# A change to a kernel

A Trainium2 kernel in Tile. Each change is traced through the code before it is run; then its result is given, and at the end why.

## The inputs

From the reference program:

~~~python
D_MODEL = 1024
BATCH = 1
SEQ = 128
DEPTH = 1
DEC_BATCH = 1
DEC_SEQ = 2048
PAST_LEN = 128
GRID_W = 64
MIX_WIDTH = D_MODEL
A_WIDTH = MIX_WIDTH // 2
B_WIDTH = MIX_WIDTH - A_WIDTH
HEAD_DIM = 64
A_HEADS = A_WIDTH // HEAD_DIM
DECAY_LORA = 64
ICLR_LORA = 64
IN_WIDTH = 4 * A_WIDTH + 4 * B_WIDTH
IN_SPLITS = tuple(int(s) for s in np.cumsum([A_WIDTH] * 4 + [B_WIDTH] * 3))
NORM_EPS = 1e-6
GN_EPS = 64e-5
kernel_name = "bidir_rwkv7_shortconv_hybrid_dit_step"
_drawn_inputs = setup_inputs
def setup_inputs(seed: int = 0) -> dict:
    key = jax.random.key(seed)
    ks = jax.random.split(key, 32)
    f32 = jnp.float32
    L = DEPTH
    def nrm(k, shape, s):
        return jax.random.normal(k, shape, f32) * s
    return {
        "x_prompt": nrm(ks[0], (BATCH, SEQ, D_MODEL), 1.0),
        "x_sample": nrm(ks[1], (DEC_BATCH, DEC_SEQ, D_MODEL), 1.0),
        "c": nrm(ks[2], (DEC_BATCH, D_MODEL), 1.0),
        "state_wkv": nrm(ks[3], (DEC_BATCH, DEPTH, 2, A_HEADS, HEAD_DIM, HEAD_DIM), 0.5),
        "c_ctx": nrm(ks[4], (D_MODEL,), 1.0),
        "w_ada": nrm(ks[5], (L, D_MODEL, 3 * D_MODEL), 0.5 * D_MODEL ** -0.5),
        "b_ada": nrm(ks[6], (L, 3 * D_MODEL), 0.02),
        "norm_g": 1.0 + nrm(ks[7], (L, D_MODEL), 0.02),
        "w_in": nrm(ks[8], (L, D_MODEL, IN_WIDTH), D_MODEL ** -0.5),
        "shift_mu": jax.random.uniform(ks[9], (L, 3, A_WIDTH), f32),
        "decay_w0": jax.random.uniform(ks[10], (L, 2, A_WIDTH), f32, -4.0, 1.0),
        "decay_down": nrm(ks[11], (L, 2, D_MODEL, DECAY_LORA), D_MODEL ** -0.5),
        "decay_up": nrm(ks[12], (L, 2, DECAY_LORA, A_WIDTH), 0.5 * DECAY_LORA ** -0.5),
        "iclr_bias": nrm(ks[13], (L, 2, A_WIDTH), 0.5),
        "iclr_down": nrm(ks[14], (L, 2, D_MODEL, ICLR_LORA), D_MODEL ** -0.5),
        "iclr_up": nrm(ks[15], (L, 2, ICLR_LORA, A_WIDTH), 0.5 * ICLR_LORA ** -0.5),
        "kk_scale": 0.85 + nrm(ks[16], (L, A_WIDTH), 0.05),
        "ka_scale": 1.0 + nrm(ks[17], (L, A_WIDTH), 0.05),
        "bonus_rk": nrm(ks[18], (L, A_WIDTH), 0.1),
        "gn_w": 1.0 + nrm(ks[19], (L, A_WIDTH), 0.02),
        "gn_b": nrm(ks[20], (L, A_WIDTH), 0.02),
        "conv_w": nrm(ks[21], (L, 3, B_WIDTH), 3.0 ** -0.5),
        "w_out": nrm(ks[22], (L, MIX_WIDTH, D_MODEL), MIX_WIDTH ** -0.5),
        "final_g": 1.0 + nrm(ks[23], (D_MODEL,), 0.02),
    }
def setup_inputs(seed=0):
    import zlib
    import numpy as np
    out = dict(_drawn_inputs(seed))
    spreads = {}
    factors = {'state_wkv': 8.0, 'gn_w': 8.0, 'gn_b': 8.0, 'final_g': 2.904}
    for name, (base, spread) in spreads.items():
        noise = np.random.default_rng([zlib.crc32(name.encode()), seed]).standard_normal(out[name].shape)
        drawn = base * np.exp(spread * noise) if base else spread * noise
        out[name] = __import__('jax').numpy.asarray(drawn.astype(out[name].dtype))
    for name, factor in factors.items():
        out[name] = (out[name] * factor).astype(out[name].dtype)
    return out
~~~

## The kernel

This version passes the check below. Parts that the changes do not touch are left out, as marked.

~~~python
import numpy as np
from contextlib import ExitStack
import concourse.bass as bass
from concourse import mybir
from concourse.masks import make_identity
F32 = mybir.dt.float32
F32R = mybir.dt.float32r
BF16 = mybir.dt.bfloat16
AF = mybir.ActivationFunctionType
ALU = mybir.AluOpType
PSUM = bass.MemoryType.PSUM
DRAM = bass.MemoryType.DRAM
NT = 2176
NCTX = 128
BLK = [(0, 384), (384, 384), (768, 384), (1152, 384), (1536, 384), (1920, 256)]
THIRD = [(0, 1), (2, 3), (4, 5)]
DEC = 0.6065306597126334
V_MU, V_W0, V_IB, V_KK, V_KA, V_RK, V_GW, V_GB, V_CW, V_NG, V_BSH, V_BSC, V_C, V_CC = (
    0, 12, 20, 28, 32, 36, 40, 44, 48, 60, 68, 76, 84, 92)
NV = 100
D_MU1, D_MUH, D_W0H, D_IBH, D_KA2, D_RKQ, D_GWH, D_GBH, D_CWH = 0, 12, 24, 32, 40, 44, 48, 52, 56
ND = 68
OPS = dict(al0=0, rh0=1, ka0=2, be0=3, be1=0, ka1=1, rh1=2, al1=3)
class Ctx:
    pass
class Pool:
    def __init__(self, K, name, side, bufs=1, space=None):
        kw = dict(space=space) if space else {}
        self.cm = K.tc.tile_pool(name=name, bufs=bufs, side=side, reuse_waits="tile", **kw)
        self.tile = self.cm.__enter__().tile
    def close(self):
        self.cm.__exit__(None, None, None)
def phase1(K):
    nc, tc, A, S = K.nc, K.tc, K.A, K.S
    V, G, P, T = nc.vector, nc.gpsimd, nc.scalar, nc.tensor
# ... lines 36 to 44 left out
    idt = cp.tile([128, 128], F32, name="idt")
    make_identity(nc, idt)
    vec = cp.tile([128, NV], F32, name="vec")
    nc.sync.dma_start(vec[:], A["vec"])
    ones = ta_.tile([128, 128], F32, tag="upraw", name="ones", bufs=1)
    nc.sync.dma_start(ones[:], A["cst"][:, 0:128])
    onr = cp.tile([128, 128], F32R, name="onr")
    V.tensor_copy(onr[:], ones[:])
    onf = cp.tile([128, 128], F32R, name="onf")
    V.tensor_scalar(onf[:], ones[:], 0.0, 1.0, ALU.mult, ALU.add)
    smask = ca.tile([128, 384], F32, name="smask")
    eps = cp.tile([128, 1], F32, name="eps")
    V.memset(eps[:], 1e-6)
    nln2 = cp.tile([128, 1], F32, name="nln2")
    V.memset(nln2[:], -0.6931471805599453)
    dv = cp.tile([128, ND], F32, name="dv")
    def ts(o, i, s1, s2=None, o0=ALU.mult, o1=ALU.add, eng=V):
        if s2 is None:
            eng.tensor_scalar(o, i, s1, None, o0)
        else:
            eng.tensor_scalar(o, i, s1, s2, o0, o1)
# ... lines 66 to 73 left out
    def vcol(i):
        return vec[:, i:i + 1]
    def dcol(i):
        return dv[:, i:i + 1]
    def load_up():
        raw = ta_.tile([128, 2, 2, 512], F32, tag="x", name="upraw", bufs=1)
        for h in range(2):
            nc.sync.dma_start(raw[h * 64:h * 64 + 64], A["wup"].rearrange("n (d p) c -> p n d c", d=2))
        parts = ca.tile([128, 6, 512], F32R, tag="upx", name="ups")
        hi, lo = parts[:, 0:4].rearrange("p (n d) c -> p n d c", d=2), parts[:, 4:6]
        for n in range(2):
            V.tensor_copy(hi[:, n], raw[:, n])
            for d in range(2):
                r = slice(d * 64, d * 64 + 64)
                V.tensor_tensor(lo[r, n], raw[r, n, d], hi[r, n, d].bitcast(F32), ALU.subtract)
                up[n, d] = (hi[:, n, d], lo[:, n])
    def load_w(cb):
        raw = wp.tile([128, 8, 128], F32, tag="wr", name=f"wr{cb}_{K.u()}", bufs=2)
        nc.sync.dma_start(raw[:], A["win"][cb])
        w = wp.tile([128, 2, 8, 128], F32R, tag="w", name=f"w{cb}_{K.u()}", bufs=4)
        P.copy(w[:, 0], raw[:])
        G.tensor_tensor(w[:, 1], raw[:], w[:, 0].bitcast(F32), ALU.subtract)
        return w
    def make_h(j, x):
        t0, n = BLK[j]
        xt, rt = x
        hh = (hr if j in (0, 3) else hl).tile([128, 2, 8, 384], F32R, tag="h", name=f"h{j}")
# ... lines 101 to 112 left out
    def dense(w, hh, n, nm):
        ps = pmm.tile([128, 384], F32, tag="mm", name=f"mm{nm}_{K.u()}")
        products(ps, w, hh, n, range(8))
        return ps
    def products(ps, w, hh, n, ks):
        for k in ks:
            T.matmul(ps[:, :n], w[:, 0, k], hh[:, 0, k, :n], start=k == 0, stop=False)
            T.matmul(ps[:, :n], w[:, 0, k], hh[:, 1, k, :n], start=False, stop=False)
            T.matmul(ps[:, :n], w[:, 1, k], hh[:, 0, k, :n], start=False, stop=k == 7)
    sc = cp.tile([128, 8, 2], F32, name="silu_c")
    th = tp.tile([128, 8, 2], F32, tag="silth", name="silth")
# ... lines 124 to 128 left out
    def load_x(j, pool=ta_, tag="x"):
        t0, n = BLK[j]
        xt = pool.tile([128, 8, 384], F32, tag=tag, name=f"x{j}")
        nc.sync.dma_start(xt[:, :, :n], A["xt"].rearrange("(k p) t -> p k t", p=128)[:, :, t0:t0 + n])
        return xt
    scp = cp.tile([128, 8, 32], F32, name="scp")
    G.memset(scp[:], 0.0)
    V.tensor_copy(scp[:, :, 0:2], sc[:])
    sel = cp.tile([128, 2], F32, name="sel")
    nc.sync.dma_start(sel[:], A["cst"][:, 512:514])
    def mod_rows(ps, wt, ks):
        for i, k in enumerate(ks):
            q = 32 * (k % 4)
            T.matmul(ps[q:q + 32, :], scp[:, k, :], wt[:, i, :], start=k < 4, stop=k >= 4)
    def parts_of(t_, n, nm, eng):
        hi = ta_.tile([128, 384], F32R, tag="hsh", name=f"hsh{nm}", bufs=1)
        lo = ta_.tile([128, 384], F32R, tag="hsl", name=f"hsl{nm}", bufs=1)
        P.copy(hi[:, :n], t_[:, :n])
        eng.tensor_tensor(lo[:, :n], t_[:, :n], hi[:, :n].bitcast(F32), ALU.subtract)
        return hi, lo
    def part_sum(o, t_, n, nm, eng=G):
        hi, lo = parts_of(t_, n, nm, eng)
        ps = pax.tile([128, 384], F32, tag="ax", name=f"ps{nm}")
        T.matmul(ps[:, :n], o[:], hi[:, :n], start=True, stop=False)
        T.matmul(ps[:, :n], o[:], lo[:, :n], start=False, stop=True)
        return ps
    def norm(j, xt, eng=G):
        t0, n = BLK[j]
        acc = ta_.tile([128, 384], F32, tag="sq", name=f"ssq{j}", bufs=1)
        P.activation(acc[:, :n], xt[:, 0, :n], AF.Square)
        for k in range(1, 8):
            sq = ta_.tile([128, 384], F32, tag="t", name=f"sqx{j}_{k}", bufs=2)
# ... lines 161 to 163 left out
        rt = ta_.tile([128, 384], F32, tag="kk", name=f"rt{j}", bufs=1)
# ... lines 165 to 168 left out
    hsl = [hr.tile([128, 8, 512], F32, tag="h", name="wadas0")]
    hsl += [hl.tile([128, 12, 512], F32, tag="h", name=f"wadas{i}") for i in range(1, 3)]
# ... lines 171 to 174 left out
    def first_products(ws, ks):
        n = BLK[0][1]
        if ks[0] == 0:
            psf.extend(pmm.tile([128, 384], F32, tag="mm", name=f"mmf{i}_{K.u()}") for i in range(len(ws)))
        for ps, w in zip(psf[-len(ws):], ws):
            products(ps, w, hs[0], n, ks)
    psm = {}
    for i, b in enumerate((0, 2, 1, 3)):
        pr = pmm.tile([128, 512], F32, tag="mm", name=f"psrow{b}")
# ... lines 184 to 194 left out
        rows = ta_.tile([128, 512], F32, tag="upraw", name=f"modrow{b}", bufs=1)
        V.tensor_copy(rows[:], pr[:])
        hf = b % 2
        if hf not in psm:
            psm[hf] = pax.tile([128, 8, 2], F32, tag="ax", name=f"psmod{hf}")
        for cb in range(4):
            T.matmul(psm[hf][:, b // 2 * 4 + cb, :], rows[:, cb * 128:(cb + 1) * 128], sel[:], start=True, stop=True)
        if b >= 2:
            gs = cp.tile([128, 4, 2], F32, name=f"gs{hf}")
            sh = cp.tile([128, 4, 2], F32, name=f"sh{hf}")
# ... lines 205 to 207 left out
            V.scalar_tensor_tensor(gs[:], gs[:], 1.0, ad(V_NG), ALU.add, ALU.mult)
            gsh.append((gs, sh))
        if i == 0:
            xb[0] = norm(0, x0, V)
# ... lines 212 to 219 left out
    NRAW = 3
    rawl = [cp.tile([128, 6, 66], F32, name=f"rawl{i}") for i in range(NRAW)]
    rawc = [cp.tile([128, 130], F32, name=f"rawc{i}") for i in range(1)]
# ... lines 223 to 228 left out
    NPP = 1
    pp = [[ca.tile([128, 6, 65], F32, name=f"pp{d}_{i}") for i in range(NPP)] for d in range(2)]
# ... lines 231 to 233 left out
    carry = cp.tile([128, 2, 3, 64], F32, name="vcarry")
    cnt = dict(raw=0, rawc=0, pp=0)
    def rot(lst, key):
        i = cnt[key]
        cnt[key] = i + 1
        return lst[i % len(lst)]
    def lat_off(j):
        return 128 if j == 0 else 0
    def shifted(ps, j, mi, g, nm, bufs=2):
        t0, n = BLK[j]
        lo = lat_off(j)
        R = (n - lo) // 64
        rp = rot(rawl, "raw")
        P.copy(rp[:, :R, 1:65], ps[:, lo:n].rearrange("p (r c) -> p r c", c=64))
        q1 = tp.tile([128, 384], F32, tag="q1", name=f"q1{nm}_{K.u()}", bufs=2)
        P.activation(q1[:, :n], ps[:, :n], AF.Identity, scale=dcol(D_MU1 + mi * 4 + g))
        s = tp.tile([128, 384], F32, tag="sh", name=f"sh{nm}_{K.u()}", bufs=2)
# ... lines 251 to 255 left out
        o = ta_.tile([128, 384], F32, tag=f"o{nm}", name=f"o{nm}_{K.u()}", bufs=bufs)
        V.scalar_tensor_tensor(o[:, :n], s[:, :n], dcol(D_MUH + mi * 4 + g), q1[:, :n], ALU.mult, ALU.add)
        return o
    def spill(name, g, j, t_, nm):
        t0, n = BLK[j]
        dst = S[f"ops{name[2]}"][OPS[name]] if name in OPS else S[name]
        nc.sync.dma_start(dst[g * 128:(g + 1) * 128, t0:t0 + n], t_[:, :n])
    def groupA(g, j, ws, hh, lw, pre):
        t0, n = BLK[j]
        nch = n // 64
        tl = lambda tag, b=1: (tp if tag == "sg" else ta_).tile([128, 384], F32, tag=tag, name=f"{tag}_{g}_{j}_{K.u()}", bufs=b)
# ... lines 267 to 281 left out
        for d in range(2):
            rows = slice(d * 64, d * 64 + 64)
            cs = slice(g * 128, g * 128 + 128)
            def lup(which):
                ps = pmm.tile([128, 384], F32, tag="mm", name=f"up{which}_{K.u()}")
                hi, lo = up[which, d]
                x = lw[which * 2 + d]
                T.matmul(ps[:, :n], hi[:, cs], x[:, :n], start=True, stop=False)
                T.matmul(ps[:, :n], lo[rows, cs], x[rows, :n], start=False, stop=True)
                return ps
# ... lines 292 to 324 left out
            spill(f"be{d}", g, j, be, "be")
            kds.append(kd)
        bs = kds[0]
        V.tensor_tensor(bs[:, :n], kds[0][:, :n], kds[1][:, :n], ALU.add)
# ... lines 329 to 331 left out
        psv = pax.tile([128, 3, 128], F32, tag="ax", name=f"psv{g}_{j}")
        for i in range(n // 128):
            T.transpose(psv[:, i, :], vS[:, i * 128:(i + 1) * 128], idt[:])
        vt = ta_.tile([128, 3, 128], F32, tag="vt", name=f"vt{g}_{j}", bufs=1)
# ... lines 336 to 340 left out
        mn = ta_.tile([128, 3, 2], F32, tag="vmean", name=f"vmean{g}_{j}", bufs=1)
# ... lines 342 to 354 left out
    def groupB(g, j, ws, hh):
        t0, n = BLK[j]
        lo = lat_off(j)
        R = (n - lo) // 64
        tl = lambda tag, b=1: tp.tile([128, 384], F32, tag=tag, name=f"{tag}_{g}_{j}_{K.u()}", bufs=b)
# ... lines 360 to 373 left out
        else:
            pv = tp.tile([128, 8, 64], F32, tag="pv", name=f"pv{g}_{j}", bufs=1)
# ... lines 376 to 397 left out
        bsv = tp.tile([128, 7, 64], F32, tag="bsv", name=f"bsv{g}_{j}", bufs=1)
# ... lines 399 to 416 left out
        ov = tp.tile([128, 7, 64], F32, tag="ob", name=f"ov{g}_{j}", bufs=1)
# ... lines 418 to 430 left out
    def gate_rows():
        for b in range(2):
            pr = pmm.tile([128, 512], F32, tag="mm", name=f"psgr{b}")
            for k2 in range(4):
                wt = wp.tile([128, 2, 512], F32, tag="wr", name=f"wgate{b}{k2}", bufs=2)
# ... lines 436 to 438 left out
            rows = ta_.tile([128, 512], F32, tag="upraw", name=f"gaterow{b}", bufs=1)
            P.copy(rows[:], pr[:])
            pg = pmm.tile([2, 512], F32, tag="mm", name=f"psgate{b}")
            T.matmul(pg[:], sel[:], rows[:], start=True, stop=True)
            gr = ta_.tile([2, 512], F32, tag="upraw", name=f"gate{b}", bufs=1)
# ... lines 444 to 446 left out
    up = {}
    def run(gen):
        for _ in gen:
            pass
    def lora_down(j, wd, wi, pre):
        n = BLK[j][1]
        nm = j % 2
        lw = [ta_.tile([128, 384], F32R, tag=f"lw{i}_{nm}", name=f"lw{i}_{j}") for i in range(4)]
        for which, (w, fn) in enumerate(((wd, AF.Tanh), (wi, AF.Copy))):
            ps = pre[which] if pre else dense(w, hs[j], n, f"l{which}")
            f = ta_.tile([128, 384], F32, tag="sq", name=f"lf{which}_{j}", bufs=1)
# ... lines 458 to 464 left out
    for t3, js in enumerate(THIRD):
# ... lines 466 to 468 left out
        for j in js:
            if j not in hs:
                if t3 == 0:
                    pre[0] = psf[2:]
                    ws = ws0 + [load_w(cb) for cb in (8, 12)]
                    nc.sync.dma_start(smask[:], A["cst"][:, 128:512])
                run(make_h(j, xb[j]))
            lws[j] = lora_down(j, wd, wi, psf[:2] if j == 0 else None)
        if t3 == 0:
            load_up()
        for g in range(4):
            if t3 or g:
                ws = [load_w(cb + g) for cb in (4, 0, 8, 12)]
            for j in js:
                groupA(g, j, ws, hs[j], lws[j], pre.pop(j, None))
        early = gate_rows() if t3 == 0 else iter(())
        if t3 == 2:
# ... lines 486 to 488 left out
        for g in range(4):
# ... lines 490 to 494 left out
            if g == 1 and t3 < 2:
                j, j2 = THIRD[t3 + 1]
                run(make_h(j, norm(j, load_x(j))))
                xb[j2] = norm(j2, load_x(j2))
        for _ in early:
# ... lines 500 to 522 left out
        cst[np.arange(128) // 32 % 2 == s, 514 + s] = 1
    cst[:, 128:512] = (np.arange(384) % 64 != 0).astype(np.float32)
    return dict(x=x, xt=xt, win=win, wup=wup, wada=wada, vec=vec, cst=cst)
SCR = {}
for _d in range(2):
    SCR[f"ops{_d}"] = (4, 512, NT)
    SCR[f"pc{_d}"] = (512, 34)
SCR.update(vt=(NT, 512), sg=(512, NT), q=(512, NT), mixT=(1024, NT))
NST = 17
MORD = ("F", "fG", "gD", "Q")
ON_DVE = "g"
LA = 3
ORDER = ("LbbbL", "", "U", "", "U", "", "BBB", "", "")
def phase2(K):
    nc, tc, A, S = K.nc, K.tc, K.A, K.S
    V, G, P, T = nc.vector, nc.gpsimd, nc.scalar, nc.tensor
    D = nc.sync.dma_start
    MF, MG, ME = (0, 1), (0, 1), (2, 3)
    B = Ctx()
    O = Ctx()
    def setup_first():
        O.r0 = Pool(K, "p2r0", "right")
        O.rI = Pool(K, "p2rI", "right")
        O.r1 = Pool(K, "p2r1", "right")
        O.pm = Pool(K, "p2m", "right", 2, PSUM)
        B.msk = O.r0.tile([128, 4, 128], F32, name="msk")
        B.mkg = O.r0.tile([128, 2, 128], F32, name="mkg")
        for i, j in enumerate((0, 2, 4, 5)):
            D(B.msk[:, i], A["msk"][:, j, 0:128])
        for i, j in enumerate((1, 3)):
            D(B.mkg[:, i], A["msk"][:, j, 64:192])
        B.I2 = O.r0.tile([128, 64], F32, name="I2")
        D(B.I2[:], A["i2"])
        B.idt = O.r0.tile([128, 128], F32, name="idt2")
        D(B.idt[:], A["idt"])
        B.hm = O.r0.tile([128, 2], F32, name="hm")
        D(B.hm[:], A["cst"][:, 514:516])
        B.slots = []
        for i in range(2):
            new_slot(O.r0)
        B.bd = ring(O.r1, 2, [128, 8, 128], "bd", zero)
        B.rr = ring(O.r1, 2, [128, 5, 8, 64], "rr", presetR)
    def new_slot(pool):
        i = len(B.slots)
        B.slots.append([tuple(pool.tile([128, 8, w], F32, tag=f"{n}{i}{d}", name=f"{n}{i}{d}", bufs=1) for n, w in (("F", 128), ("GA", 128), ("Q", 64))) for d in range(2)])
    def spare(i, name, dt):
        tags = ["F10", "GA10", "F11", "GA11", "F00", "F01", "GA00", "GA01"]
        if i >= 8:
            return O.rI.tile([128, 1024], dt, tag="ab", name=name, bufs=2)
        return O.r0.tile([128, 1024], dt, tag=tags[i], name=name, bufs=1)
    def setup_rest():
        O.l0 = Pool(K, "p2l0", "left")
        O.l1 = Pool(K, "p2l1", "left")
        O.p2 = Pool(K, "p2s", "left", 2, PSUM)
        O.pS = Pool(K, "p2S", "left", 2, PSUM)
        O.pY = Pool(K, "p2Y", "left", 2, PSUM)
        O.r2 = Pool(K, "p2r2", "right")
        new_slot(O.r2)
        cp = O.l0
        B.o64 = cp.tile([128, 128], F32, name="o64")
        D(B.o64[:], A["cst"][:, 0:128])
        V.tensor_scalar(B.o64[:], B.o64[:], 1.0 / 64, None, ALU.mult)
        B.o64r = cp.tile([128, 128], F32R, name="o64r")
        V.tensor_copy(B.o64r[:], B.o64[:])
        vec = cp.tile([128, 4], F32, name="vec2")
        D(vec[:], A["vec"][:, V_GW:V_GW + 4])
        B.gwh = cp.tile([128, 4], F32, name="gwh")
        V.tensor_scalar(B.gwh[:], vec[:], 0.5, None, ALU.mult)
        B.geps = cp.tile([128, 1], F32, name="geps")
        V.memset(B.geps[:], 64e-5)
        B.pc = cp.tile([128, 8, 34], F32, name="pc")
        for d in range(2):
            D(B.pc[d * 64:d * 64 + 64], S[f"pc{d}"].rearrange("(e c) n -> c e n", c=64))
        lt = ring(O.l1, 2, [128, 2, 8, 128], "stl", lambda t_: presetS(vl(t_)))
        rt = ring(O.l1, 2, [128, 2, 2, 8, 64], "str", presetS)
        B.lt, B.rt = lambda: vl(lt()), rt
        B.bu = O.l1.tile([128, 16, 32], F32, name="bu")
        B.zb = O.l1.tile([128, 2, 8, 128], F32, name="zb")
        zero(B.zb)
    def ring(pool, n, shape, name, init=None):
        l = [pool.tile(shape, F32, name=f"{name}{i}") for i in range(n)]
        if init:
            for t_ in l:
                init(t_)
        st = [0]
        def get():
            st[0] += 1
            return l[(st[0] - 1) % n]
        return get
    def copy(k, dst, src, negate=False):
        if negate:
            if k in ON_DVE:
                V.tensor_scalar(dst, src, -1.0, None, ALU.mult)
            else:
                P.activation(dst, src, AF.Copy, scale=-1.0)
        else:
            (V.tensor_copy if k in ON_DVE else P.copy)(dst, src)
    def zero(t_):
        G.memset(t_[:], 0.0)
    i2b = lambda n: B.I2[:].unsqueeze(1).broadcast_to((128, n, 64))
    def presetR(t_):
        V.tensor_copy(t_[:, 2], i2b(8))
    def vl(t_):
        return t_[:].rearrange("p h u (b t) -> p b h u t", b=2)
    def presetS(t_):
        for hd in range(2):
            V.tensor_copy(t_[0:64, 0, hd], B.I2[0:64].unsqueeze(1).broadcast_to((64, 8, 64)))
    def tl(shape, tag, b, pool=None, dt=F32):
        return (pool or O.l0).tile(shape, dt, tag=tag, name=f"{tag}_{K.u()}", bufs=b)
    stages = []
    for p in range(4):
        for b in range(4):
            stages.append([(0, [(p, 2 + 8 * b + u) for u in range(8)], b), (1, [(p, 2 + 8 * (3 - b) + u) for u in range(8)], 3 - b)])
    stages.append([(d, [(u // 2, u % 2) for u in range(8)], None) for d in range(2)])
    def load(dst, d, k, units, part):
        a, b = part.start, part.stop
        p, c0 = units[0]
        n = len(units)
        src = S[f"ops{d}"][k]
        if p == units[-1][0]:
            D(dst[part], src[p * 128 + a:p * 128 + b, c0 * 64:(c0 + n) * 64].rearrange("p (u t) -> p u t", t=64))
        else:
            src = src[p * 128:(p + n // 2) * 128, 0:128].rearrange("(g p) t -> p g t", p=128)[part]
            for u in range(2):
                D(dst[part].rearrange("p (g u) t -> p u g t", u=2)[:, u], src[:, :, u * 64:u * 64 + 64])
    def load_v(dst, units):
        if units[0][0] == units[-1][0]:
            p, c0 = units[0]
            D(dst.rearrange("t u h v -> t u (h v)"), S["vt"][c0 * 64:(c0 + 8) * 64, p * 128:(p + 1) * 128].rearrange("(u t) c -> t u c", t=64))
        else:
            for u in range(2):
                D(dst.rearrange("t (g u) h v -> t u g (h v)", u=2)[:, u], S["vt"][u * 64:u * 64 + 64, :].rearrange("t (g c) -> t g c", g=4))
    H0, H1, FULL = slice(0, 64), slice(64, 128), slice(0, 128)
    def make_bd(t_, src):
        copy("b", t_[0:64, :, 64:128], src[0:64])
        copy("c", t_[64:128, :, 0:64], src[64:128])
    def load_stk(t_, g, k, us):
        units = g.units[us]
        p, c0 = units[0]
        src = S[f"ops{g.d}"][k]
        n = 4 if p == units[-1][0] else 2
        for i in range(4 // n):
            dst = t_[0:64, 1, :, us.start + n * i:us.start + n * (i + 1)]
            x = src[(p + i) * 128:(p + i + 1) * 128, c0 * 64:(c0 + n) * 64]
            if t_ is g.rt:
                D(dst.rearrange("c h u t -> c h (u t)"), x.rearrange("(h c) t -> c h t", h=2))
            else:
                for hd in range(2):
                    D(dst[:, hd], x[hd * 64:hd * 64 + 64].rearrange("c (u t) -> c u t", t=64))
    def half(g, n):
        h = n if g.d == 0 else 1 - n
        return slice(h * 4, h * 4 + 4)
    def partL(s):
        st = Ctx()
        st.g = []
        for gi, (d, units, blk) in enumerate(stages[s]):
            g = Ctx()
            st.g.append(g)
            g.d, g.units, g.blk = d, units, blk
            g.rr = B.rr()
            if blk is None:
                for i, k in ((0, 0), (1, 1), (3, 2), (4, 3)):
                    load(g.rr[:, i], d, k, units, FULL)
            else:
                p, c0 = units[0]
                src = S[f"ops{d}"][:, p * 128:(p + 1) * 128, c0 * 64:(c0 + 8) * 64]
                for i, k in ((0, 0), (3, 2)):
                    D(g.rr[:, i:i + 2].rearrange("p k u t -> p k (u t)"), src[k:k + 2].rearrange("k p t -> p k t"))
        return st
    def partM(s, st):
        at = S["at"][s]
        for gi, g in enumerate(st.g):
            d = g.d
            rr = g.rr
            pb, qb = B.bd(), B.bd()
            make_bd(pb, rr[:, 0])
            make_bd(qb, rr[:, 4])
            g.F, g.GA, q = B.slots[s % LA][gi]
            g.Q = q[:].rearrange("p (k u) t -> p k (u t)", u=2)
            def transposes():
                pq = O.pm.tile([128, 4, 128], F32, tag="m", name=f"psQ{s}_{gi}")
                for k in range(4):
                    T.transpose(pq[:, k, :], rr[:, 4, 2 * k:2 * k + 2, :].rearrange("p u t -> p (u t)"), B.idt[:])
                copy("q", g.Q, pq[:])
            def product(h, dst, w, x, mask, nm):
                ps = O.pm.tile([128, 4, 128], F32, tag="m", name=f"ps{nm}{s}_{gi}_{h}")
                for i in range(4):
                    u = h * 4 + i
                    T.matmul(ps[:, i, :].rearrange("p (a b) -> p a b", b=64), w[:, u, :], x[:, :, u, :], start=True, stop=True)
                V.tensor_tensor(dst[:, h * 4:h * 4 + 4, :], ps[:], mask.unsqueeze(1).broadcast_to((128, 4, 128)), ALU.mult)
            def blocks():
                dg = tl([128, 8, 32], "dg", 1, O.rI)
                P.activation(dg[:], g.GA[:, :, 64:96], AF.Identity, scale=B.hm[:, 0:1])
                V.scalar_tensor_tensor(dg[:], g.GA[:, :, 96:128], B.hm[:, 1:2], dg[:], ALU.mult, ALU.add)
                nc.scalar.dma_start(at[gi * 8:gi * 8 + 8].rearrange("u s b j i -> (s b j) u i"), dg[:])
            F = lambda h: product(h, g.F, pb, rr[:, 2:4], B.msk[:, MF[d]], "F")
            GA = lambda h: product(h, g.GA, qb, rr[:, 1::-1], B.mkg[:, MG[d]], "G")
            ops = dict(Q=transposes, F=lambda: F(0), f=lambda: F(1), G=lambda: GA(0), g=lambda: GA(1), D=blocks)
            for piece in MORD:
                for c in piece:
                    ops[c]()
                yield
    def partI(s, st):
        at = S["at"][s]
        ab = tl([128, 32, 32], "ab", 2, O.rI)
        for h in range(2):
            D(ab[h * 64:h * 64 + 64].rearrange("p j i -> p (j i)"), at.rearrange("u s b j i -> (u s b) (j i)"))
        zt = tl([128, 16, 32], "zt", 2, O.rI)
        zf = zt[:].rearrange("p a b -> p (a b)")
        tmp = tl([128, 512], "ztmp", 1, O.rI)
        dg = tl([128, 16], "dgp", 1, O.rI)
        G.memset(zt[:], 0.0)
        for h in range(2):
            G.memset(zf[h * 64:(h + 1) * 64, h:512:34], 1.0)
        G.tensor_copy(dg[:], ab[:].rearrange("p j i -> p (j i)")[:, 1:1024:66])
        G.tensor_scalar(zf[0:64, 1:512:34], dg[0:64], -1.0, None, ALU.mult)
        tv = tmp[:].rearrange("p (j m) -> p j m", m=16)
        G.tensor_tensor(tv, ab[:, :, 0:32:2], dg[:].unsqueeze(1).broadcast_to((128, 32, 16)), ALU.mult)
        G.tensor_tensor(ab[:, :, 1:32:2], ab[:, :, 1:32:2], tv, ALU.subtract)
        for m in range(15):
            j, kn, n = 2 * m, m + 1, 30 - 2 * m
            tv = tmp[:, :kn * 2 * n].rearrange("p (q r i) -> p q r i", r=2, i=n)
            G.tensor_tensor(tv, ab[:, j:j + 2, j + 2:32].unsqueeze(1).broadcast_to((128, kn, 2, n)),
                            zt[:, :kn, j:j + 2].unsqueeze(3).broadcast_to((128, kn, 2, n)), ALU.mult)
            for r in range(2):
                G.tensor_tensor(zt[:, :kn, j + 2:32], zt[:, :kn, j + 2:32], tv[:, :, r], ALU.subtract)
        G.dma_start(S["zt"][s].rearrange("h u s b q i -> (h u s b) (q i)"), zf)
# ... lines 750 to 773 left out
    def partU(s, st):
        pu = O.p2.tile([128, 16, 32], F32, tag="s", name=f"psU{s}")
# ... lines 776 to 782 left out
        pw = O.p2.tile([128, 16, 32], F32, tag="s", name=f"psW{s}")
# ... lines 784 to 792 left out
    ynew = {}
    pend = []
    def partB(s, st):
        for n in range(2):
            for gi, g in enumerate(st.g):
                us = half(g, n)
                g.E.append(tl([128, 4, 2, 128], "E", 4))
                px = O.p2.tile([128, 4, 128], F32, tag="s", name=f"psX{s}_{gi}_{n}")
                for i in range(4):
                    T.matmul(px[:, i, :], B.zb[:, gi, us.start + i, :], g.F[:, us.start + i, :], start=True, stop=True)
                for hd in range(2):
                    copy("x" if hd else "y", g.fs[64:128, :, hd, us], px[64 - hd * 64:128 - hd * 64].rearrange("p u (b t) -> p b u t", b=2), True)
            yield
            for h2 in range(2):
                for gi, g in enumerate(st.g):
                    us = half(g, n)
                    k = (h2 if g.d == 0 else 1 - h2) * 2
                    pe = O.p2.tile([128, 2, 2, 128], F32, tag="s", name=f"psE{s}_{gi}_{n}{h2}")
                    for i in range(2):
                        for hd in range(2):
                            T.matmul(pe[:, i, hd, :].rearrange("p (b t) -> p b t", b=2), g.lt[:, :, hd, us.start + k + i].rearrange("p b t -> p (b t)"), g.rt[:, :, hd, us.start + k + i], start=True, stop=True)
                    V.tensor_tensor(g.E[n][:, k:k + 2].rearrange("p a b c -> p (a b) c"), pe[:].rearrange("p a b c -> p (a b) c"),
                                    B.msk[:, ME[g.d]].unsqueeze(1).broadcast_to((128, 4, 128)), ALU.mult)
                yield
    def partS(s, st, nxt):
        ys = [O.pY.tile([128, 8, 64], F32, tag="Y", name=f"psY{s}_{gi}") for gi in range(2)]
        for i in range(8):
            for gi, g in enumerate(st.g):
                d = g.d
                ctx = g.blk is None
                u = i % 4 * 2 + i // 4 if ctx else i
                u = u if d == 0 else 7 - u
                p, c = g.units[u]
                if ctx:
                    first = c == (0 if d == 0 else 1)
                    lastc = not first
                else:
                    first = c == (2 if d == 0 else 33)
                    lastc = c == (33 if d == 0 else 2)
                sv = g.sv
                n, k = (u // 4 if d == 0 else 1 - u // 4), u % 4
                if first:
                    if ctx:
                        G.memset(sv[0:64, u], 0.0)
                    else:
                        x = sv[0:64, u]
                        D(x, A["st0"][:, d, 2 * p:2 * p + 2, :])
                        mn = tl([64, 2], "mn", 2)
                        V.tensor_reduce(mn[:], x, mybir.AxisListType.X, ALU.add)
                        V.tensor_scalar(mn[:], mn[:], -1.0 / 64, None, ALU.mult)
                        V.tensor_tensor(x, x, mn[:].unsqueeze(2).broadcast_to((64, 2, 64)), ALU.add)
                if not (lastc and not ctx):
                    sp = O.pS.tile([128, 2, 64], F32, tag="S", name=f"psS{s}_{gi}_{i}")
                    r = slice(d * 64, d * 64 + 64)
                    for hd in range(2):
                        T.matmul(sp[r, hd, :], g.E[n][:, k, hd, 0:64], sv[:, u, hd, :], start=True, stop=True)
                    if ctx and lastc:
                        so = tl([64, 2, 64], "so", 2)
                        dst = so[:]
                    elif (not ctx) and i == 7:
                        dst = nxt.g[gi].sv[0:64, 0 if d == 0 else 7]
                    else:
                        dst = sv[0:64, u + (1 if d == 0 else -1)]
                    V.tensor_tensor(dst, sp[r], B.pc[r, 2 * p:2 * p + 2, c:c + 1].broadcast_to((64, 2, 64)), ALU.mult)
                    if ctx and lastc:
                        D(S["nst"][:, d, 2 * p:2 * p + 2, :], so[:])
                for hd in range(2):
                    T.matmul(ys[gi][hd * 64:(hd + 1) * 64, u, :], sv[:, u, hd, :], g.E[n][:, k, hd, 64:128], start=True, stop=True)
            yield
        for gi, g in enumerate(st.g):
            p = g.units[0][0]
            key = (p, g.blk)
            if key not in ynew:
                y = tl([128, 512], "y", 5)
                copy("o", y[:], ys[gi][:].rearrange("p a b -> p (a b)"))
                ynew[key] = y
            else:
                y = ynew.pop(key)
                V.tensor_tensor(y[:], ys[gi][:].rearrange("p a b -> p (a b)"), y[:], ALU.add)
                pend.append(finish(p, g.blk, y))
    def finish(p, blk, y):
        t0 = NCTX + 512 * blk if blk is not None else 0
        sg = tl([128, 512], "sg", 1)
        if blk is None:
            parts = [(pp_, slice(pp_ * 128, pp_ * 128 + 128)) for pp_ in range(4)]
        else:
            parts = [(p, slice(0, 512))]
        def fetch(nm, t_):
            if blk is None:
                D(t_[:].rearrange("p (g t) -> p g t", t=128), S[nm][:, 0:128].rearrange("(g p) t -> p g t", p=128))
            else:
                D(t_[:], S[nm][p * 128:(p + 1) * 128, t0:t0 + 512])
        fetch("sg", sg)
        if blk is None:
            pmn = O.p2.tile([128, 512], F32, tag="s", name=f"psmean{K.u()}")
            T.matmul(pmn[:], B.o64[:], y[:], start=True, stop=True)
            V.tensor_tensor(y[:], y[:], pmn[:], ALU.subtract)
        w = tl([128, 512], "w", 1)
        P.activation(w[:], y[:], AF.Square)
        wh = tl([128, 512], "wh", 1, dt=F32R)
        wl = tl([128, 512], "wl", 1, dt=F32R)
        copy("w", wh[:], w[:])
        V.tensor_tensor(wl[:], w[:], wh[:].bitcast(F32), ALU.subtract)
        yield
        pvr = O.p2.tile([128, 512], F32, tag="s", name=f"psvar{K.u()}")
        T.matmul(pvr[:], B.o64r[:], wh[:], start=True, stop=False)
        T.matmul(pvr[:], B.o64r[:], wl[:], start=False, stop=True)
        P.activation(w[:], pvr[:], AF.Sqrt, bias=B.geps[:])
        for c4 in range(4):
            V.reciprocal(w[:, c4 * 128:c4 * 128 + 128], w[:, c4 * 128:c4 * 128 + 128])
            yield
        V.tensor_tensor(y[:], y[:], w[:], ALU.mult)
        q = tl([128, 512], "w", 1)
        fetch("q", q)
        for g_, cs in parts:
            V.scalar_tensor_tensor(y[:, cs], y[:, cs], B.gwh[:, g_:g_ + 1], sg[:, cs], ALU.mult, ALU.mult)
        yield
        V.tensor_tensor(y[:], y[:], q[:], ALU.add)
        if blk is None:
            D(S["mixT"][0:512, 0:128].rearrange("(g p) t -> p g t", p=128), y[:].rearrange("p (g t) -> p g t", t=128))
        else:
            D(S["mixT"][p * 128:(p + 1) * 128, t0:t0 + 512], y[:])
        yield
    sts = {}
    def first(s):
        sts[s] = partL(s)
        yield from partM(s, sts[s])
        partI(s, sts[s])
    def early():
        setup_first()
        for s in range(2):
            yield from first(s)
    def main():
        setup_rest()
        run = lambda gen: [None for _ in gen]
        W = partW(0, sts[0])
        next(W)
        run(first(2))
        sts[LA] = partL(LA)
        run(partU(0, sts[0]))
        bb = partB(0, sts[0])
        next(W)
        for _ in range(3):
            next(bb)
        tail = iter(())
        for s in range(NST):
            st = sts.pop(s)
            more = s + 1 < NST
            W = partW(s + 1, sts[s + 1]) if more else iter(())
            uu = partU(s + 1, sts[s + 1]) if more else iter(())
            own, bb = bb, partB(s + 1, sts[s + 1]) if more else iter(())
            gens = dict(L=W, b=own, U=uu, B=bb)
            def emit(k):
                for c in ORDER[k]:
                    next(gens[c], None)
            if s < NST - 1:
                emit(0)
            else:
                run(own)
            if s == NST - 3:
                O.pm.close()
                O.r2.close()
                O.r1.close()
                K.weights()
                tail = K.ahead()
            if s == NST - 1:
                O.l1.close()
                run(tail)
                tail = K.tail()
            m = partM(s + LA, sts[s + LA]) if s + LA < NST else iter(())
            todo = [pend.pop(0) for _ in range(len(pend) if s > NST - 4 else min(1, len(pend)))]
            for i, _ in enumerate(partS(s, st, sts.get(s + 1))):
                next(m, None)
                next(tail, None)
                if s < NST - 1:
                    emit(i + 1)
                for f in todo[:1] if s < NST - 3 else todo:
                    next(f, None)
            for f in todo:
                run(f)
            run(m)
            if s + LA + 1 < NST:
                sts[s + LA + 1] = partL(s + LA + 1)
            if s + LA < NST:
                partI(s + LA, sts[s + LA])
        for f in pend:
            for _ in f:
                pass
        for p in (O.pY, O.pS, O.p2):
            p.close()
        K.rest(tail)
        for p in (O.l0, O.rI, O.r0):
            p.close()
    K.early, K.main, K.spare = early, main, spare
def layout2(I):
    f = lambda n: np.asarray(I[n], np.float32)
    st0 = np.ascontiguousarray(f("state_wkv")[0, 0].transpose(3, 0, 1, 2))
    r = np.arange(64)
    one = np.ones((64, 64), np.float32)
    m = np.ones((128, 6, 192), np.float32)
    row, col = r[:, None], r[None, :]
    for i, c in enumerate([col < row, col >= row, col <= row, col > row]):
        b = np.concatenate([one, c.astype(np.float32)], 1)
        m[:64, i, :128], m[64:, i, :128] = b, b
    for i, c in ((4, col >= row), (5, col <= row)):
        m[:64, i] = 1
        m[64:, i, :128] = np.concatenate([one, c.astype(np.float32)], 1)
    i2 = np.concatenate([np.eye(64, dtype=np.float32)] * 2, 0)
    return dict(st0=st0, msk=m, i2=i2, idt=np.eye(128, dtype=np.float32))
SCR2 = dict(at=(NST, 16, 2, 2, 32, 32), zt=(NST, 2, 16, 2, 2, 16, 32), nst=(64, 2, 8, 64))
def phase3(K):
    nc, tc, A, S = K.nc, K.tc, K.A, K.S
    V, G, P, T = nc.vector, nc.gpsimd, nc.scalar, nc.tensor
    D = nc.sync.dma_start
    O = Ctx()
    wk = {}
    CONV, ATT = (4, 5, 6, 7), (0, 1, 2, 3)
    TILES = [5 + i for i in range(12)] + [1, 2, 3, 4, 0]
    AHEAD = TILES[:3]
    z0 = {}
    def load_k(k, hi, lo, eng):
        raw = O.r.tile([128, 1024], F32, tag="raw", name=f"woraw{k}", bufs=1)
        D(raw[:], A["wout"][k * 128:(k + 1) * 128, :])
        P.copy(hi[:], raw[:])
        eng.tensor_tensor(lo[:], raw[:], hi[:].bitcast(F32), ALU.subtract)
        wk[k] = (hi, lo)
    def load_m(pool, i, ks, b):
        t0 = i * 128
        a = "c" if ks is CONV else "a"
        mx = pool.tile([128, 4, 128], F32, tag=f"mx{a}", name=f"mx{a}{i}", bufs=1)
        D(mx[:], S["mixT"].rearrange("(k p) t -> p k t", p=128)[:, ks[0]:ks[0] + 4, t0:t0 + 128])
        mh = pool.tile([128, 4, 128], F32R, tag=f"mh{a}", name=f"mh{a}{i}", bufs=b)
        ml = pool.tile([128, 4, 128], F32R, tag=f"ml{a}", name=f"ml{a}{i}", bufs=b)
        P.copy(mh[:], mx[:])
        V.tensor_tensor(ml[:], mx[:], mh[:].bitcast(F32), ALU.subtract)
        return mh, ml
    def products(ps, ms, cs, ks, start, stop):
        mh, ml = ms
        for n, k in enumerate(ks):
            hi, lo = wk[k]
            T.matmul(ps[:], mh[:, n], hi[:, cs], start=start and n == 0, stop=False)
            T.matmul(ps[:], mh[:, n], lo[:, cs], start=False, stop=False)
            T.matmul(ps[:], ml[:, n], hi[:, cs], start=False, stop=stop and n == 3)
    HALF = [slice(0, 512), slice(512, 1024)]
    def weights():
        O.r = Pool(K, "p3r", "right")
        O.pr = Pool(K, "p3pr", "right", 2, PSUM)
        O.pu = O.pr
        for k in CONV:
            load_k(k, *[O.r.tile([128, 1024], F32R, name=f"wo{a}{k}") for a in "hl"], V)
        z0[AHEAD[0]] = O.r.tile([128, 1024], F32, name="z0_0")
    def ahead():
        for i in AHEAD:
            ms = load_m(O.r, i, CONV, 1)
            if i not in z0:
                z0[i] = K.spare(5 + len(z0), f"z0_{i}", F32)
            for h in range(2):
                ps = O.pr.tile([128, 512], F32, tag="u", name=f"psa{i}_{h}")
                products(ps, ms, HALF[h], CONV, True, True)
                P.copy(z0[i][:, HALF[h]], ps[:])
                yield
    def tail():
        O.l = Pool(K, "p3l", "left")
        for k in ATT:
            load_k(k, *[K.spare((8, 9, 4, 5, 0, 1, 2, 3)[k * 2 + n], f"wo{a}{k}", F32R) for n, a in enumerate("hl")], G)
        gb = O.l.tile([128, 2, 1024], F32, name="gb")
        for s in range(2):
            D(gb[:, s], S["gate"][s:s + 1, :].broadcast_to((128, 1024)))
        fg = O.l.tile([128, 1024], F32, name="fg")
        D(fg[:], A["fg"].broadcast_to((128, 1024)))
        eps = O.l.tile([128, 1], F32, name="eps3")
        V.memset(eps[:], 1e-6)
        yield
        def tl(shape, tag, i, dt=F32, b=2):
            return O.l.tile(shape, dt, tag=tag, name=f"{tag}{i}", bufs=b)
        for i in TILES:
            t0 = i * 128
            mc = load_m(O.r, i, CONV, 1) if i not in z0 else None
            ma = load_m(O.l, i, ATT, 2)
            xt = tl([128, 1024], "x3", i)
            D(xt[:], A["x"][t0:t0 + 128, :])
            z = tl([128, 1024], "z", i)
            s = 1 if i == 0 else 0
            ss = tl([128, 2], "ss", i)
            sq = tl([128, 512], "sq", i, b=1)
            last = i == TILES[-1]
            for n, cs in enumerate(HALF):
                ps = O.pu.tile([128, 512], F32, tag="u", name=f"psu{i}_{cs.start}")
                if mc:
                    products(ps, mc, cs, CONV, True, False)
                products(ps, ma, cs, ATT, not mc, True)
                if mc:
                    V.tensor_tensor(z[:, cs], ps[:], gb[:, s, cs], ALU.mult)
                else:
                    V.tensor_tensor(z[:, cs], ps[:], z0[i][:, cs], ALU.add)
                    V.tensor_tensor(z[:, cs], z[:, cs], gb[:, s, cs], ALU.mult)
                (V if last else G).tensor_tensor(z[:, cs], z[:, cs], xt[:, cs], ALU.add)
                P.activation(sq[:], z[:, cs], AF.Square, accum_out=ss[:, n:n + 1])
            V.tensor_tensor(ss[:, 0:1], ss[:, 0:1], ss[:, 1:2], ALU.add)
            P.activation(ss[:, 0:1], ss[:, 0:1], AF.Sqrt, bias=eps[:], scale=1.0 / 1024)
            V.reciprocal(ss[:, 0:1], ss[:, 0:1])
            for cs in HALF if last else [slice(0, 1024)]:
                V.scalar_tensor_tensor(z[:, cs], z[:, cs], ss[:, 0:1], fg[:, cs], ALU.mult, ALU.mult)
                D(S["y"][t0:t0 + 128, cs], z[:, cs])
            yield
    def rest(gen):
        O.pl = Pool(K, "p3pl", "left", 6, PSUM)
        O.pu = O.pl
        for _ in gen:
            pass
        for p in (O.pl, O.pr, O.l, O.r):
            p.close()
    K.weights, K.ahead, K.tail, K.rest = weights, ahead, tail, rest
def layout3(I):
    f = lambda n: np.asarray(I[n], np.float32)
    return dict(wout=np.ascontiguousarray(f("w_out")[0]), bgate=np.ascontiguousarray(f("b_ada")[:, 2048:]),
                fg=np.ascontiguousarray(f("final_g")[None]))
def build(nc, tc, A, outs):
    K = Ctx()
    K.nc, K.tc, K.A = nc, tc, A
    n = [0]
    def u():
        n[0] += 1
        return n[0]
    K.u = u
    K.S = dict(outs)
    for name, shape in {**SCR, **SCR2, "gate": (2, 1024)}.items():
        if name not in K.S:
            K.S[name] = tc.dram_tile(list(shape), F32, name=f"scr_{name}")[:]
    phase3(K)
    phase2(K)
    phase1(K)
    K.main()
def kernel(**inputs):
    import concourse.bacc as _bacc
    import concourse.tile as _tile
    from concourse.bass_utils import run_bass_kernel_spmd as _run
    L = {**layout(inputs), **layout2(inputs), **layout3(inputs)}
    nc = _bacc.Bacc("TRN2", target_bir_lowering=False, num_devices=1)
    arrays = {f"in_{k}": v for k, v in L.items()}
    A = {k: nc.dram_tensor(f"in_{k}", v.shape, F32, kind="ExternalInput").ap() for k, v in L.items()}
    outs = {"y": nc.dram_tensor("out_y", (NT, 1024), F32, kind="ExternalOutput").ap(),
            "nst": nc.dram_tensor("out_nst", (64, 2, 8, 64), F32, kind="ExternalOutput").ap()}
    with _tile.TileContext(nc, schedule_with_timeline_sim=True) as tc:
        build(nc, tc, A, outs)
    r = _run(nc, [arrays], core_ids=[0]).results[0]
    y, s = r["out_y"], r["out_nst"]
    return (y[None, :NCTX].copy(), y[None, NCTX:].copy(), np.ascontiguousarray(s.transpose(1, 2, 3, 0))[None, None])
~~~

## The check

Each version is built for the chip and then run in the instruction-level simulator with its race detector on. The run must end, and the outputs must be finite and agree with the reference within bounds. A version can fail by a data race, a semaphore race, a deadlock, NaN or inf, wrong values, a read of memory that it has not written, or a refusal by the build. The simulator fills memory that was never written with NaN and refuses most reads of bytes that still belong to an earlier tile. Tile gives a tile its slot at its first write; tiles of one tag take their slots in the order in which the code first writes them, while other ready work may be reordered; a deadlock over slots is found when the kernel is built.

## Change 1, to the kernel above

~~~diff
--- before.py
+++ after.py
@@ -633,7 +633,7 @@
     for p in range(4):
         for b in range(4):
             stages.append([(0, [(p, 2 + 8 * b + u) for u in range(8)], b), (1, [(p, 2 + 8 * (3 - b) + u) for u in range(8)], 3 - b)])
-    stages.append([(d, [(u // 2, u % 2) for u in range(8)], None) for d in range(2)])
+    stages.insert(0, [(d, [(u // 2, u % 2) for u in range(8)], None) for d in range(2)])
     def load(dst, d, k, units, part):
         a, b = part.start, part.stop
         p, c0 = units[0]
@@ -912,8 +912,10 @@
             D(S["mixT"][0:512, 0:128].rearrange("(g p) t -> p g t", p=128), y[:].rearrange("p (g t) -> p g t", t=128))
         else:
             D(S["mixT"][p * 128:(p + 1) * 128, t0:t0 + 512], y[:])
+        K.mixed[blk] = K.mixed.get(blk, 0) + 1
         yield
     sts = {}
+    K.mixed = {}
     def first(s):
         sts[s] = partL(s)
         yield from partM(s, sts[s])
@@ -949,6 +951,7 @@
                 emit(0)
             else:
                 run(own)
+            todo = [pend.pop(0) for _ in range(len(pend) if s > NST - 4 else min(1, len(pend)))]
             if s == NST - 3:
                 O.pm.close()
                 O.r2.close()
@@ -959,8 +962,9 @@
                 O.l1.close()
                 run(tail)
                 tail = K.tail()
+                for f in todo:
+                    run(f)
             m = partM(s + LA, sts[s + LA]) if s + LA < NST else iter(())
-            todo = [pend.pop(0) for _ in range(len(pend) if s > NST - 4 else min(1, len(pend)))]
             for i, _ in enumerate(partS(s, st, sts.get(s + 1))):
                 next(m, None)
                 next(tail, None)
@@ -1007,7 +1011,7 @@
     O = Ctx()
     wk = {}
     CONV, ATT = (4, 5, 6, 7), (0, 1, 2, 3)
-    TILES = [5 + i for i in range(12)] + [1, 2, 3, 4, 0]
+    TILES = [0] + [5 + i for i in range(12)] + [1, 2, 3, 4]
     AHEAD = TILES[:3]
     z0 = {}
     def load_k(k, hi, lo, eng):
@@ -1068,6 +1072,7 @@
         for i in TILES:
             t0 = i * 128
             mc = load_m(O.r, i, CONV, 1) if i not in z0 else None
+            assert K.mixed[(i - 1) // 4 if i else None] == (4 if i else 1)
             ma = load_m(O.l, i, ATT, 2)
             xt = tl([128, 1024], "x3", i)
             D(xt[:], A["x"][t0:t0 + 128, :])
~~~

### Trace

1. Hunks in order.
   - `stages.insert(0, ...)`: the context stage moves from index 16 to 0, and the latent stages become 1..16. This touches which units use the slots `s % LA`, `S["at"][s]`, `S["zt"][s]`, the `sv` carry and the `y` slots.
   - `K.mixed[blk] = ...` and `K.mixed = {}`: a Python counter.
   - `todo` is popped before the pool closes.
   - At s=16, `for f in todo: run(f)` comes before `partS`.
   - `TILES` starts with 0, so AHEAD is [0, 5, 6].
   - An assert on `K.mixed` precedes `load_m(O.l, i, ATT, 2)`.

2. Does the state chain survive?
   - Stage 0 is ctx. For d=0, i=0..7 gives u=0,2,4,6,1,3,5,7. For i<4, c=0, so `G.memset(sv[0:64, u], 0.0)` runs and the update goes to u+1. For i≥4, `lastc` holds and `so` goes to `nst`.
   - d=1 mirrors this with u=7..0. The `nxt` branch requires `not ctx`, so nothing is handed to stage 1.
   - Stage 1 (p=0, b=0) has c=2 for d=0 and c=33 for d=1. Both are `first`, and `sv` is loaded from `st0`.
   - Stage 4 ends p=0 with `lastc`, so its update is skipped. Stage 15 to 16 hands over through `sts.get(16)`.
   - Stage 16 at i=7 has c=33 or c=2, so `nxt=None` is never dereferenced. The chain closes.

3. Are the `E` tiles ready, and can their 4 slots turn over?
   - `partB` has six yields. Three run before stage 0 (`for _ in range(3)`), and `emit(0)` gives `bbb`. Both n exist before `partS`.
   - The ctx order reads E[0] at i=0,1,4,5, later than a latent stage does (i=0..3). Stage 1's E[0] tiles are created by `BBB` in `emit(6)`, after i=5. The last read of E[0] precedes the reuse, so no reader sits behind its own slot's next tile.
   - E[1] is last read at i=7. Its successors come in the next `emit(0)`.

4. Could stage 0 read scratch too early? `load` reads columns 0:128 of all four p. These are spilled by `groupA` for j=0 in the first third. Where phase 1 runs `K.early` is left out. The old stage 0 needed columns up to 2176 for d=1, a later dependency than these. `q`, `sg` and `vt` of the context likewise come from j=0.

5. `y` has 5 slots.
   - End of s=0: one live (X). X finishes in s=1: `finish` has seven yields and is advanced after each of eight yields, so it ends before the tail of `partS` makes new tiles.
   - s=1: 2 live. s=2: 4. s=3: 4, with A and B pending. s=4: A ends, 3 live. s=5: B ends, 2 new, 4 live. s=6: C ends, 2 new, 5 live. s=7: D ends, 4 live.
   - The cycle repeats. s=13 ends with C and D pending plus 2 new, 4 live. s=14 takes both (14 > 13), then 2 new, 4 live. s=15 takes none. The maximum is 5, which fits.

6. Two finishes interleave at s=14 on single-buffer tags `w`, `sg`, `wh` and `wl`. Can they cycle? First writes of `w` are w1, w2, q1, q2. q1 needs w2 free, and w2's chain (square, split, variance, sqrt, reciprocal, multiply) needs neither `sg2` nor q1. `sg1` is read in the gwh multiply, which needs no q1. No cycle.

7. The ctx finish now runs at s=1 with an extra `psmean` in tag "s". Its step follows `emit(1)`, which is empty, and the tile is read at once by `V.tensor_tensor(y...)`. `o64`, `gwh` and `geps` come from `setup_rest`. Closed.

8. Are `mixT` rows written before tail reads?
   - At s=16, `todo` holds p=3's finishes for blk 2 and 1, run whole before `next(tail)`. Eight nexts give one setup step and seven tiles: 0,5,6,7,8,9,10.
   - Tile 0 wants `mixed[None] == 1`, true since s=1. Tiles 5..8 want blk 1 and tiles 9,10 want blk 2, both at 4.
   - Tiles 11..16 and 1..4 run in `K.rest`, after `for f in pend` finishes blk 3 and 0. Every assert holds.
   - Exhausted `todo` generators tolerate `next(f, None)`, and the early run uses `O.l0` and `O.p2`, both open.

9. AHEAD with tile 0: its conv rows come from phase 1's `groupB`, whose write lines are left out. `z0[0]` is the `O.r` tile, and 5 and 6 take spare 6 and 7, the same indices as before. Tile 0 then uses `gb[:, 1]` through `s = 1 if i == 0`. `last` is tile 4.

10. Pool closes at s=14 and 16 go by position. Stage 15 was latent before. Stage 16, now latent, has `run(own)` before `O.l1.close()`, and its U and W are emitted in s=15. `partW` is left out and `partU` partly; nothing printed in `partU` depends on the stage's kind.

11. Weighing: no fault found. The riskiest new access is tile 5 of the tail reading attention rows of `mixT` during s=16, closed by `for f in todo: run(f)`. Next is the later E[0] read of the ctx stage, closed by `BBB` standing at index 6. The residue is the unseen stage-kind code. The forecast is a pass.

Verdict before the run: it passes the check (chance of passing: 86 in 100).

### Result

The version passed the check.

## Why change 1 passed

A near version produced NaN or inf:

~~~text
NonfiniteError: scr_mixT_64 has 16384 nan elements, 25%
~~~

From that version to this one:

~~~diff
--- before.py
+++ after.py
@@ -913,6 +913,8 @@
         else:
             D(S["mixT"][p * 128:(p + 1) * 128, t0:t0 + 512], y[:])
+        K.mixed[blk] = K.mixed.get(blk, 0) + 1
         yield
     sts = {}
+    K.mixed = {}
     def first(s):
         sts[s] = partL(s)
@@ -950,4 +952,5 @@
             else:
                 run(own)
+            todo = [pend.pop(0) for _ in range(len(pend) if s > NST - 4 else min(1, len(pend)))]
             if s == NST - 3:
                 O.pm.close()
@@ -960,6 +963,7 @@
                 run(tail)
                 tail = K.tail()
+                for f in todo:
+                    run(f)
             m = partM(s + LA, sts[s + LA]) if s + LA < NST else iter(())
-            todo = [pend.pop(0) for _ in range(len(pend) if s > NST - 4 else min(1, len(pend)))]
             for i, _ in enumerate(partS(s, st, sts.get(s + 1))):
                 next(m, None)
@@ -1069,4 +1073,5 @@
             t0 = i * 128
             mc = load_m(O.r, i, CONV, 1) if i not in z0 else None
+            assert K.mixed[(i - 1) // 4 if i else None] == (4 if i else 1)
             ma = load_m(O.l, i, ATT, 2)
             xt = tl([128, 1024], "x3", i)
~~~

The rule comes from the code. A tail load must be traced after `finish` has stored the attention rows it reads, since a store traced later cannot be what the load waits for.

With the context stage first, p=3's blocks 1 and 2 complete only at stage 15, so their finishes fall in s=16, where `K.tail()` starts. `finish` stores to `S["mixT"]` on its seventh `next`, at i=6. Inside the loop, `next(tail, None)` comes before `next(f, None)`. The first call is setup, the second is tile 0, and the third, at i=2, loads tile 5. Without early finishing, tiles 5 to 9 (i=2 to 6) would all be loaded before p=3's store.

The moved `todo` and `for f in todo: run(f)` put both stores ahead of every tail load.

The near run's message fits. An attention load is 128 × 4 × 128 = 65536 elements, and 16384 of them, 25%, are one 128 × 128 piece, here p=3's. The message names `scr_mixT_64` but no tile; tile 5 is likely.

The kernel before the change was protected by its stage order. The context stage was last, so p=3's blocks 1 and 2 were finished during s=15.

On a chip. No chip run of this version is shown, and a pass in the simulator leaves that open.

The trace in hindsight. The forecast was right. Step 8 decided it: it placed p=3's finishes for blocks 2 and 1 before the first `next(tail)` and matched tiles 5 to 10 to them. Recounting bears out the other steps too: at most five live `y` tiles (at s=6), `E[0]` reads at i=0,1,4,5 with `BBB` emitted after i=5, seven yields in `finish`, and spares 6 and 7 for `z0`. 

Steps 4, 9 and 10 leaned on left-out lines: where `K.early` runs, `groupB`'s writes, and `partU` and `partW`. The pass settles these for the simulator only.

Step 8 did not count when the stores would have come without the early run, which is what the near version shows.

To carry over. When stages are reordered around interleaved generators, count the `next` call on which each DRAM store is traced and the one on which its consumer's load is traced. Require the store to come first for every tile, especially in the last stages.
